# A change to a kernel

A Trainium2 kernel in raw Bass. Each change is traced through the code before it is run; then its result is given, and at the end why.

## The inputs

From the reference program:

~~~python
D_MODEL = 2048
BATCH = 1
SEQ = 256
DEPTH = 2
CHUNK = 64
N_A = max(1, DEPTH // 2)
N_B = DEPTH - N_A
EPS = 1e-6
PLE_DIM = 256
D_FF = 4 * D_MODEL
SSM_EXPAND = 2
D_INNER = SSM_EXPAND * D_MODEL
SSM_HEADDIM = 64
SSM_HEADS = D_INNER // SSM_HEADDIM
SSM_GROUPS = 8
SSM_STATE = 128
CONV_W = 4
GN = SSM_GROUPS * SSM_STATE
CONV_DIM = D_INNER + 2 * GN
IN_PROJ_DIM = D_INNER + CONV_DIM + SSM_HEADS
MLA_HEADS = 16
QK_NOPE = 128
QK_ROPE = 64
QK_HEAD = QK_NOPE + QK_ROPE
V_HEAD = 128
Q_LORA = 512
KV_LORA = 512
ROPE_THETA = 10000.0
Q_BLOCK = 128
kernel_name = 'yoco_mamba2_mla_hybrid'
~~~

The reference program's inputs, by name, type and shape:

~~~text
x: float32 [1, 256, 2048]
p: float32 [2, 1, 256, 256]
positions: int32 [1, 256]
ln_mix: float32 [2, 2048]
ln_mlp: float32 [2, 2048]
mlp_w1: float32 [2, 2048, 8192]
mlp_w2: float32 [2, 8192, 2048]
ple_norm: float32 [2, 2048]
ple_gate_w: float32 [2, 2048, 2048]
ple_proj_w: float32 [2, 256, 2048]
ssm_in_w: float32 [1, 2048, 10304]
ssm_conv_w: float32 [1, 4, 6144]
ssm_conv_b: float32 [1, 6144]
ssm_dt_bias: float32 [1, 64]
ssm_a_log: float32 [1, 64]
ssm_d: float32 [1, 64]
ssm_norm: float32 [1, 4096]
ssm_out_w: float32 [1, 4096, 2048]
kv_in_norm: float32 [2048]
w_dkv: float32 [2048, 512]
ckv_norm: float32 [512]
w_kr: float32 [2048, 64]
w_uk: float32 [512, 2048]
w_uv: float32 [512, 2048]
k_nope_norm: float32 [128]
k_rope_norm: float32 [64]
w_dq: float32 [1, 2048, 512]
cq_norm: float32 [1, 512]
w_uq: float32 [1, 512, 3072]
q_nope_norm: float32 [1, 128]
q_rope_norm: float32 [1, 64]
mla_out_w: float32 [1, 2048, 2048]
~~~

## The kernel

This version passes the check below. Parts that the changes do not touch are left out, as marked.

~~~python
import math
from contextlib import ExitStack, contextmanager
import numpy as np
import concourse.bass as bass
from concourse import mybir
F32, F32R, BF16, I32 = mybir.dt.float32, mybir.dt.float32r, mybir.dt.bfloat16, mybir.dt.int32
ALU, ACT, AX = mybir.AluOpType, mybir.ActivationFunctionType, mybir.AxisListType
P = 128
TOK, NT = 256, 2
D = 2048
KT = D // P
D_FF = 4 * D
PLE = 256
EPS = 1e-6
D_INNER, HEADS, HDIM, GROUPS, STATE, CONV_W = 2 * D, 64, 64, 8, 128, 4
# ... lines 16 to 18 left out
CONV_TILES = (D_INNER + 2 * GN) // P
COL_Z, COL_X, COL_B = 0, D_INNER, 2 * D_INNER
COL_DT = 2 * D_INNER + 2 * GN
MH, NOPE, ROPE, VH, LORA = 16, 128, 64, 128, 512
QH = NOPE + ROPE
HALF = ROPE // 2
QUADS, QUAD = 4, 4
THETA = 10000.0
SCALE = float(QH) ** -0.5
NB = D // 512
# ... lines 29 to 33 left out
Q2 = QUAD * QH - 512
# ... lines 35 to 37 left out
V_MIX, V_MLP, V_PLE, V_KVIN, V_CKV, V_CQ, V_KN, V_QN = 0, 32, 64, 96, 112, 116, 120, 121
V_CONV = 128
V_SSM = 384
V_ROWS = (V_QN + 1, P, (CONV_W + 1) * CONV_TILES - P, D_INNER // P)
DT, DA, NCS, WGT, SKIP = 0, 2, 4, 6, 8
class Walk:
# ... lines 44 to 49 left out
    def tick(self, name):
        k = self.k.get(name, 0)
        self.k[name] = k + 1
        return k
    def now(self, name, less=0):
        return self.at(name, self.k.get(name, 0) - less)
# ... lines 56 to 79 left out
def trunk_kernel(nc, x, p, positions, ln_mix, ln_mlp, mlp_w1, mlp_w2, ple_norm, ple_gate_w, ple_proj_w,
# ... lines 81 to 84 left out
    with ctx:
        def sb(name, shape, dt=F32):
            return ctx.enter_context(nc.sbuf_tensor(name, shape, dt))
        def sem(name):
            return ctx.enter_context(nc.semaphore(name))
        NH = NT * QUAD
        h = sb("h", [P, NT, D])
        xa = sb("xa_hi", [P, KT, TOK], F32R), sb("xa_lo", [P, KT, TOK], F32R)
        ya = sb("ya_hi", [P, KT, TOK], F32R), sb("ya_lo", [P, KT, TOK], F32R)
# ... lines 94 to 96 left out
        ident, upper = sb("ident", [P, P]), sb("upper", [P, P])
        identb = sb("identb", [P, P], BF16)
        amask = sb("amask", [P, 3 * P], BF16)
        vt = sb("vt", [P, 4 * P])
        bc = sb("bc", [P, 5, 64])
        hq = sb("hq", [P, 10, HEADS])
        cos, sin = sb("cos", [P, NT, HALF]), sb("sin", [P, NT, HALF])
# ... lines 104 to 109 left out
        scratch = sb("scratch", [P, SCRATCH])
# ... lines 111 to 122 left out
        late = at[0]
# ... lines 124 to 134 left out
        vrows, pos_f, freq = part(4, P), part(NT), part(HALF)
        ang, turns = part(NT, HALF), part(NT, HALF)
# ... lines 137 to 141 left out
        qf, sqf = part(NT, QUAD * QH), part(NT, QUAD * QH)
        q8, sq8 = (v.rearrange("p t n -> p (t n)").rearrange("p (n d) -> p n d", d=QH) for v in (qf, sqf))
        ktm, vtm = part(NT, 512), part(NT, 512)
# ... lines 145 to 147 left out
        qrp, kr_t = part(NT * QUAD, P), part(TOK)
        prob = [part(3 * P), part(3 * P)]
        prob_t = part(3 * P)
        kr_tm, krp = part(NT, ROPE), part(NT, P)
        krow_t = sqf[0:ROPE, 0, 0:TOK]
        ksq = part(NT, 512)
        bank = [ctx.enter_context(nc.psum_tensor(f"acc{n}", [P, 512], F32)) for n in range(4)]
        acc = {"A": bank[0:2], "B": bank[2:4]}
        tp = ctx.enter_context(nc.psum_tensor("tp", [P, 4, TOK], F32))
        mid = [ctx.enter_context(nc.psum_tensor(f"mid{n}", [P, 512], F32)) for n in range(2)]
        tflat = tp[:, :, :].rearrange("p a b -> p (a b)")
        ttok = tflat.rearrange("p (t n) -> p t n", t=NT)
        tbank = tflat[:, 0:512]
# ... lines 161 to 168 left out
        S = {n: sem(n) for n in (
            "hi",
            "lo",
            "used",
            "ahi",
            "act",
# ... lines 175 to 244 left out
        def _(sp):
# ... lines 246 to 251 left out
            def unit(weight, cols, r0=0):
                v = row_tiles(weight)
                for k in range(KT // 2):
                    load(v[:, bass.ds(r0 + 2 * k, 2), cols])
# ... lines 256 to 260 left out
            def rows(column, vec):
                sp.dma_start(vrows[column % P:column % P + vec.shape[0], column // P], vec)\
                    .then_inc(S["vec"], 16)
# ... lines 264 to 290 left out
            def mlp(layer):
                up, down = mlp_w1[layer], mlp_w2[layer]
                unit(up, c512(0))
                with w.rounds(3, MLP_ROUND) as q:
                    for j in range(1, 4):
                        unit(up, bass.ds(q * D + 512 * j, 512))
                    for n in range(NB):
                        unit(down, c512(512 * n), q * KT)
                    unit(up, bass.ds(q * D + D, 512))
                for j in range(1, 4):
                    unit(up, c512(3 * D + 512 * j))
                for n in range(NB):
                    unit(down, c512(512 * n), 3 * KT)
# ... lines 304 to 315 left out
            def heads(i):
                for col, cols in ((0, 512), (512, Q2)):
                    for k in range(2):
                        load(uq[:, 2 * k:2 * k + 2, bass.ds(i * (QUAD * QH) + col, cols)],
                             lambda v, cols=cols: v[:, :, 0:cols])
# ... lines 321 to 336 left out
        def _(pool):
            w = Walk(pool)
            def own(ins):
                ins.then_inc(S["po"], 1)
                w.tick("po")
                pool.wait_ge(S["po"], w.now("po"))
            values = (-0.5, EPS, 1.0 / D, 1.0 / LORA, 1.0 / NOPE, 1.0 / ROPE)
# ... lines 344 to 349 left out
            pool.affine_select(out=ident[:, :], in_=ident[:, :], compare_op=ALU.not_equal, fill=1.0,
                               base=0, pattern=[[-1, P]], channel_multiplier=1).then_inc(S["setup"], 1)
            pool.affine_select(out=identb[:, :], in_=identb[:, :], compare_op=ALU.not_equal, fill=1.0,
                               base=0, pattern=[[-1, P]], channel_multiplier=1)
            pool.affine_select(out=upper[:, :], in_=upper[:, :], compare_op=ALU.is_ge, fill=0.0,
                               base=0, pattern=[[1, P]], channel_multiplier=-1)
# ... lines 356 to 365 left out
            def stream_root(n):
                pool.wait_ge(S["sums"], (n + 1) * NB)
# ... lines 368 to 372 left out
            pool.wait_ge(S["vt"], 1)
# ... lines 374 to 376 left out
            with w.rounds(GROUPS, {"po": 2}) as i:
# ... lines 378 to 383 left out
                pool.wait_ge(S["tm"], i + NB)
                pool.tensor_copy(bg, bct[:, :, bass.ds(i, 1), :].rearrange("p a o t -> p (a o) t"))
                pool.tensor_copy(hqg, hq[:, :, bass.ds(i * GH, GH)])
                pool.tensor_copy(gng, vt[:, bass.ds(i * 4 + V_SSM, 4)]).then_inc(S["gp"], 1)
# ... lines 388 to 396 left out
            root(small[:, 4:6], ROPE, small[:, 10:12]).then_inc(S["crs"], 1)
# ... lines 398 to 420 left out
            for n in range(NB):
                pool.wait_ge(S["hadd"], HADDS - NB + 1 + n)
                pool.dma_start(o[:, :, c512(512 * n)], h[:, :, c512(512 * n)]).then_inc(S["outd"], 16)
            pool.wait_ge(S["outd"], 16 * NB)
        @block.scalar
        def _(act):
            w = Walk(act)
            def own(ins):
                ins.then_inc(S["ac"], 1)
                w.tick("ac")
                act.wait_ge(S["ac"], w.now("ac"))
# ... lines 432 to 438 left out
            def unit(jobs=None, halves=8, cols=512):
                before = w.k.get("G", 0)
                for n in range(halves):
                    split(cols)
                    for job in (jobs or {}).get(n, ()):
                        job(before)
            def take(dst, pair, signal, func=ACT.Copy, n=None, late=0, root=None):
                def job(before):
                    act.wait_ge(S["used"], w.at("G", before + late))
                    for t in range(NT):
                        scale = 1.0 if n is None else rstd[:, n, t:t + 1]
                        last = act.activation(dst(t), acc[pair][t][:, 0:dst(t).free_size()], func, scale=scale)
                    w.tick(signal)
                    last.then_inc(S[signal], 1)
                return job
            def act_hi(dst, src=None, event=None):
                def job(before=None):
                    name = event or "tm"
                    act.wait_ge(S[name], w.at(name, w.tick(name) + 1))
                    w.tick("ahi")
                    act.activation(dst, tmp[:, :, :] if src is None else src, ACT.Copy)\
                        .then_inc(S["ahi"], 1)
                return job
# ... lines 462 to 469 left out
            def sums(n, blk, event="hadd"):
                def job(before=None):
                    if event == "hadd":
                        act.wait_ge(S["hadd"], w.at("hadd", w.tick("hadd") + 1))
                    squares(lambda t: h[:, t, c512(512 * blk)], lambda t: ssq[:, n, t, blk:blk + 1], "sums")
                return job
            def tiles(dst, blk):
                return dst[0][:, 4 * blk:4 * blk + 4]
            for t in range(NT):
                act.dma_start(h[:, t], x[0, t * P:(t + 1) * P, :]).then_inc(S["xin"], 16)
            for n, v in enumerate((ssm_dt_bias[0], ssm_a_log[0], ssm_d[0], q_rope_norm[0], k_rope_norm)):
                act.dma_start(bc[:, n], v.partition_broadcast(P)).then_inc(S["loads"], 16)
# ... lines 482 to 489 left out
            def take_narrow(dst, pair, late=1):
                def job(before):
                    act.wait_ge(S["used"], before + late)
                    act.activation(dst, acc[pair][0][0:HEADS, 0:TOK], ACT.Copy).then_inc(S["nt"], 1)
                return job
            def rope_sines(before):
                act.wait_ge(S["rope_arg"], 1)
                act.activation(sin[:, :, :], ang, ACT.Sin)
                act.activation(cos[:, :, :], turns, ACT.Sin).then_inc(S["rope"], 1)
                act.wait_ge(S["rs"], 1)
            def softplus(before):
                act.wait_ge(S["dt_x"], 1)
                act.activation(pad[1], pad[1], ACT.Exp)
                act.activation(bc[:, 1], bc[:, 1], ACT.Exp).then_inc(S["dt_e"], 1)
# ... lines 504 to 508 left out
            def rows_out(pair, after_x=False):
                rows = take(lambda t: r_sb[:, t], pair, "xr", n=0)
                def job(before):
                    if after_x:
                        act.wait_ge(S["Tb"], w.at("Tb", w.tick("Tb") + 1))
                    rows(before)
                return job
            def conv_first(taps):
                def job(before=None):
                    act.wait_ge(S["Tc"], w.at("Tc", w.tick("Tc") + 1))
                    if taps is gcv:
                        act.wait_ge(S["gc"], w.at("gc", w.tick("gc") + 1))
                    for j in range(4):
                        last = act.activation(tmp[:, j], tp[:, j], ACT.Identity,
                                              scale=taps[:, CONV_W - 1, j:j + 1],
                                              bias=taps[:, CONV_W, j:j + 1])
                    w.tick("c0")
                    last.then_inc(S["c0"], 1)
                return job
            def conv_silu(dst):
                def job(before=None):
                    act.wait_ge(S["cv"], w.at("cv", w.tick("cv") + 1))
                    w.tick("si")
                    act.activation(dst, tmp[:, :, :], ACT.Silu).then_inc(S["si"], 1)
# ... lines 533 to 540 left out
            def decays(before=None):
                act.wait_ge(S["sg"], w.at("sg", w.tick("sg") + 1))
                w.tick("ex")
                act.activation(dec_all, dec_all, ACT.Exp, scale=-1.0).then_inc(S["ex"], 1)
            def cb_between(before=None):
                act.wait_ge(S["Tcb"], w.at("Tcb", w.tick("Tcb") + 1))
                w.tick("off")
                act.activation(cbo, tflat[:, P:2 * P], ACT.Copy).then_inc(S["off"], 1)
            def y_sums(before=None):
                act.wait_ge(S["yg"], w.at("yg", w.tick("yg") + 1))
# ... lines 551 to 564 left out
            unit(conv_jobs("B", gcv, xs_t))
            unit({3: [gate_z, decays], 4: [cb_between]})
            unit({0: [y_sums], 3: [rows_out("B", True)], 5: [act_hi(tiles(ya, 0))], 6: [conv_first(gcv)],
                  7: [conv_silu(xs_t)]})
            with w.rounds(GROUPS - 2, SSD_ROUND):
                unit({3: [gate_z], 6: [decays]})
                unit({0: [cb_between], 7: [y_sums]})
                unit({3: [act_hi(tiles(ya, 0))], 4: [rows_out("B", True)], 6: [conv_first(gcv)],
# ... lines 573 to 579 stand in the diff
                src = tp[:, :, :]
                def middle(pair, j):
                    return {3: [take(lambda t: r_sb[:, t], pair, "r", ACT.Relu, n)],
                            5: [act_hi(tiles(ya, j), src, "Tu")]}
                unit(first)
                act.wait_ge(S["rs"], n + 1)
                with w.rounds(3, MLP_ROUND):
                    for j in range(4):
                        unit(middle(pp[j % 2], j))
# ... lines 589 to 592 left out
                act.dma_start(p_sb, p[layer, 0].rearrange("(t p) n -> p t n", p=P)).then_inc(S["pin"], 16)
# ... lines 594 to 598 left out
            def gates(layer, pp):
# ... lines 600 to 602 left out
                def gate(j):
                    take_gate = take(lambda t: r_sb[:, t], pp[j % 2], "gs", ACT.Sigmoid, n)
                    def job(before):
                        if layer and j:
                            act.wait_ge(S["hadd"], w.at("hadd", w.tick("hadd") + 1))
                        take_gate(before)
# ... lines 609 to 625 left out
            mlp(0, "BA", {1: [sums(1, 1), act_hi(tiles(xa, 1))], 3: [sums(1, 2), act_hi(tiles(xa, 2))],
                          5: [sums(1, 3), act_hi(tiles(xa, 3))]})
            gates(0, "BA")
            def take_c(dst, pair, col):
                def job(before):
                    act.wait_ge(S["rs"], 4)
                    if pair:
                        take(dst, pair, "ev", n=3)(before)
                        act.wait_ge(S["ev"], w.now("ev"))
                    else:
                        act.wait_ge(S["Tn"], 2)
                        for t in range(NT):
                            last = act.activation(dst(t), tbank[:, t * ROPE:(t + 1) * ROPE], ACT.Copy,
                                                  scale=rstd[:, 3, t:t + 1])
                        last.then_inc(S["kt"], 1)
# ... lines 641 to 646 stand in the diff
            start = w.k["G"]
            split()
            act_hi(tiles(ya, 3))()
            split()
            take_c(lambda t: sq_sb[:, t], "A", 2)(start)
            take_narrow(krow_t, "B")(start)
            split()
# ... lines 654 to 659 stand in the diff
                w.tick("qt")
                act.activation(dst, tp[:, :, :], ACT.Copy, scale=gain).then_inc(S["qt"], 1)
            def exps(j):
                act.wait_ge(S["mx"], w.at("mx", w.tick("mx") + 1))
                b = STAT + 8 * (j % 2)
                act.activation(prob[j % 2][:, 0:P], mid[j % 2][:, 0:P], ACT.Exp, scale=SCALE,
                               bias=small[:, b + 2:b + 3], accum_out=small[:, b + 4:b + 5])
                w.tick("pe")
                act.activation(prob[j % 2][:, P:3 * P], mid[j % 2][:, P:3 * P], ACT.Exp, scale=SCALE,
                               bias=small[:, b + 3:b + 4], accum_out=small[:, b + 5:b + 6])\
                    .then_inc(S["pe"], 1)
            def prob_copy():
# ... lines 672 to 690 stand in the diff
                        bass.ds(i * QUAD + j, 1)
                    act_hi(ya[0][:, head], tflat[:, 512:512 + TOK], "To")()
                steps = (lambda: copied(q_t, vt[:, V_QN:V_QN + 1]), lambda: copied(qr_t, 1.0),
                         lambda: copied(k_t, vt[:, V_KN:V_KN + 1]),
                         lambda: exps(0), lambda: exps(1), prob_copy, lambda: out_hi(0),
                         prob_copy, lambda: exps(2), lambda: out_hi(1),
                         prob_copy, lambda: exps(3), lambda: out_hi(2), prob_copy, lambda: out_hi(3))
                for n, step in enumerate(steps):
# ... lines 699 to 715 stand in the diff
            with w.rounds(QUADS - 1, QUAD_ROUND) as i:
                qa, qb, keys, values = take_heads(w.k["G"] - 2)
                attend(i, {2: [short_split], 3: [short_split, split, qa], 4: [split], 5: [qb, split],
                           6: [keys], 9: [split], 14: [split, split]})
                values()
# ... lines 721 to 723 left out
            unit({3: [sums(4, 0), act_hi(tiles(xa, 0))], 6: [sums(4, 1), act_hi(tiles(xa, 1))]})
            unit({5: [sums(4, 2), act_hi(tiles(xa, 2))]})
            mlp(1, "AB", {5: [sums(4, 3), act_hi(tiles(xa, 3))]})
            gates(1, "AB")
        @block.vector
        def _(dve):
            w = Walk(dve)
            def own(ins):
                ins.then_inc(S["dv"], 1)
                w.tick("dv")
                dve.wait_ge(S["dv"], w.now("dv"))
            def on(event, n=None):
                dve.wait_ge(S[event], w.at(event, w.tick(event) + 1))
# ... lines 737 to 739 left out
            def rest(cols=512):
                g = w.tick("G")
                dve.wait_ge(S["hi"], w.at("G", g + 1))
                dve.tensor_tensor(w_lo[:, g % SPL, :, 0:cols], raw[:, g % RAW, :, 0:cols],
                                  w_hi[:, g % SPL, :, 0:cols].bitcast(F32), ALU.subtract).then_inc(S["lo"], 1)
            def unit(jobs=None, halves=8, cols=512):
                before = w.k.get("G", 0)
                for n in range(halves):
                    rest(cols)
                    for job in (jobs or {}).get(n, ()):
                        job(before)
            def tiles(dst, blk):
                return dst[0][:, 4 * blk:4 * blk + 4], dst[1][:, 4 * blk:4 * blk + 4]
            def lo(dst, src=None):
                def job(before=None):
                    on("ahi")
                    signal(dve.tensor_tensor(dst[1], tmp[:, :, :] if src is None else src,
                                             dst[0].bitcast(F32), ALU.subtract), "act")
                return job
            def gain(col, event="Th"):
                def job(before=None):
                    on(event)
                    g = gng if col is None else vt[:, col:col + 4]
                    signal(dve.tensor_tensor(tmp[:, :, :], tp[:, :, :],
                                             g.unsqueeze(2).to_broadcast([P, 4, TOK]), ALU.mult), "tm")
                return job
            def add(pair, blk, late=0):
                def job(before):
                    dve.wait_ge(S["used"], w.at("G", before + late))
                    for t in range(NT):
                        v = h[:, t, c512(512 * blk)]
                        last = dve.tensor_tensor(v, acc[pair][t][:, :], v, ALU.add)
                    signal(last, "hadd")
# ... lines 773 to 779 stand in the diff
                on("Th")
                if blk == NB - 1:
                    dve.wait_ge(S["act"], 1)
                for m, psum in enumerate(first_psum[blk]):
                    g = vt[:, V_MIX + 4 * blk + 2 * m:V_MIX + 4 * blk + 2 * m + 2]
                    last = dve.tensor_tensor(first_tmp[blk][:, 2 * m:2 * m + 2], psum,
                                             g.unsqueeze(2).to_broadcast([P, 2, TOK]), ALU.mult)
                signal(last, "tm")
            def first_lo(blk):
                lo(tiles(xa, blk), first_tmp[blk])()
            for step, blk in ((first_gain, 0), (first_gain, 1), (first_gain, 2), (first_lo, 0), (first_gain, 3),
# ... lines 791 to 793 left out
            def rope_angles(before):
# ... lines 795 to 810 left out
                dve.tensor_scalar(turns, turns, -1.0, math.pi / 2, ALU.mult, ALU.add).then_inc(S["rope_arg"], 1)
# ... lines 812 to 819 left out
            def dt_log(before):
                dve.wait_ge(S["dt_e"], 1)
                own(dve.tensor_scalar(pad[2], pad[1], 1.0, None, ALU.add))
                dve.tensor_scalar(hq[:, WGT:WGT + 2], pad[2], -1.0, TINY, ALU.add, ALU.add).then_inc(S["dt_u"], 1)
# ... lines 824 to 840 left out
            def conv_taps(taps, lags):
                def job(before=None):
                    if lags[0] == 1:
                        on("c0")
                    for d in lags:
                        for j in range(4):
                            v = tmp[:, j, d:TOK]
                            last = dve.scalar_tensor_tensor(v, tp[:, j, 0:TOK - d],
                                                            taps[:, CONV_W - 1 - d, j:j + 1], v,
                                                            ALU.mult, ALU.add)
                        if d < lags[-1]:
                            own(last)
                    if lags[-1] == CONV_W - 1:
                        signal(last, "cv")
                    else:
                        own(last)
                return job
            def heads(v, kind):
                return hqg[:, kind].unsqueeze(2).to_broadcast([P, GH, HDIM])
            def exponents(before=None):
                on("gp")
                dve.wait_ge(S["csb"], w.at("csb", w.tick("csb")) * (16 * NT) + 16 * NT)
                for b in range(NT):
                    for n in range(GH):
                        last = dve.tensor_scalar(dec[b][:, n], dec[b][:, n], hqg[:, NCS + b, n:n + 1], 0.0,
                                                 ALU.subtract, ALU.max)
                signal(last, "sg")
            def x_dt(before=None):
                on("Tb")
# ... lines 870 to 875 left out
            def decay_cb(before=None):
# ... lines 877 to 885 left out
            def y_gate(before=None):
# ... lines 887 to 895 left out
            def y_norm(before=None):
# ... lines 897 to 902 left out
            def y_lo(before=None):
                lo(tiles(ya, 0))()
            static = taps_t[:, :, D_INNER // P:]
            unit({0: [rope_angles], 3: [dt_row], 5: [dt_log]})
            for n in range(4):
                jobs = {6: [conv_taps(static[:, :, 4 * n:4 * n + 4], (1, 2, 3))]}
                if n == 0:
                    jobs[2] = [dt_sums]
                unit(jobs)
            unit({6: [conv_taps(gcv, (1, 2, 3))]})
            unit({0: [exponents], 3: [x_dt], 6: [decay_cb]})
            unit({0: [y_gate], 2: [y_norm], 5: [y_gain, y_lo], 7: [conv_taps(gcv, (1, 2, 3))]})
            def before_out(job):
                return lambda before: job(before - 8)
            with w.rounds(GROUPS - 2, SSD_ROUND):
                unit({2: [exponents], 5: [add("B", 0, 2)], 6: [x_dt], 7: [add("A", 1, 4)]})
# ... lines 919 to 926 stand in the diff
                def middle(pair, j):
                    def square(before):
                        on("r")
                        signal(dve.tensor_tensor(sq_sb[:, :, :], r_sb[:, :, :], r_sb[:, :, :], ALU.mult), "sq")
                    return {3: [square], 5: [lo(tiles(ya, j), tp[:, :, :])]}
                unit(first)
                with w.rounds(3, MLP_ROUND):
                    for j in range(4):
                        unit(middle(pp[j % 2], j))
                    for j in range(4):
                        unit({3: [add(pp[j % 2], j)]})
                for j in range(4):
                    unit(middle(pp[j % 2], j))
                for j in range(3):
                    jobs = {3: [add(pp[j % 2], j)], 5: [gain(V_PLE + 16 * layer + 4 * j)], 6: [lo(tiles(xa, j))]}
                    if j == 2:
                        jobs[0] = [lo((pt[0][:, :, :], pt[1][:, :, :]), tp[:, 0:2, :])]
                    unit(jobs)
            def gates(layer, pp):
                def gated(j):
                    def job(before):
                        on("gs")
                        if j == 0:
                            dve.wait_ge(S["pj"], 4 * layer + 4)
                        own(dve.tensor_tensor(r_sb[:, :, :], r_sb[:, :, :], prj[:, :, c512(512 * j)], ALU.mult))
                        v = h[:, :, c512(512 * j)]
                        signal(dve.tensor_tensor(v, v, r_sb[:, :, :], ALU.add), "hadd")
# ... lines 954 to 967 left out
            mlp(0, "BA", {0: [lo(tiles(xa, 0))], 1: [gain(V_MLP + 4), add_out(2)], 2: [lo(tiles(xa, 1))],
                          3: [gain(V_MLP + 8), add_out(3)], 4: [lo(tiles(xa, 2))],
                          5: [gain(V_MLP + 12)], 6: [lo(tiles(xa, 3))]})
            gates(0, "BA")
            kv = lambda j: gain(V_KVIN + 4 * j)
            def normalised(v, col, n):
                dve.wait_ge(S["crs"], n)
                for t in range(NT):
                    last = dve.tensor_scalar(v[:, t], v[:, t], small[:, col + t:col + t + 1], None, ALU.mult)
                return last
            def normal_cq(before):
                normalised(r_sb, 6, 1).then_inc(S["cn"], 1)
# ... lines 980 to 989 left out
            rest(Q2)
            normalised(sq_sb, 8, 2).then_inc(S["cn"], 1)
            rest(Q2)
# ... lines 993 to 995 left out
            def rotate(dst, v, cs, sn, a, b):
                dve.tensor_tensor(a, v[0], cs, ALU.mult)
                own(dve.tensor_tensor(b, v[1], sn, ALU.mult))
                own(dve.tensor_tensor(dst[0], a, b, ALU.subtract))
# ... lines 1000 to 1011 stand in the diff
                on("hs")
                dve.tensor_reduce(small[:, 32:40], sq8[:, :, NOPE:QH], AX.X, ALU.add)
                signal(dve.tensor_reduce(small[:, 16:24], sq8[:, :, 0:NOPE], AX.X, ALU.add), "st")
            def q_scaled():
                on("qrs")
                signal(dve.tensor_tensor(qn, qn, small[:, 48:56].unsqueeze(2).to_broadcast([P, NH, NOPE]),
                                         ALU.mult), "qn")
            def k_sums():
                on("hs")
                signal(dve.tensor_reduce(small[:, 24:32].rearrange("p (t n) -> p t n", t=NT),
                                         ksq.rearrange("p t (n d) -> p t n d", d=NOPE), AX.X, ALU.add), "st")
# ... lines 1023 to 1026 left out
            def attend(i, beside):
# ... lines 1028 to 1040 left out
                def out_lo(j):
                    head = slice(i * QUAD + j, i * QUAD + j + 1) if isinstance(i, int) else \
                        bass.ds(i * QUAD + j, 1)
                    lo((ya[0][:, head], ya[1][:, head]), tflat[:, 512:512 + TOK].unsqueeze(1))()
                steps = ((maxima, 0), (maxima, 1), (probabilities, 0), (probabilities, 1), (out_lo, 0), (maxima, 2),
                         (probabilities, 2), (out_lo, 1), (maxima, 3), (probabilities, 3), (out_lo, 2), (out_lo, 3))
                for n, (step, j) in enumerate(steps):
                    for job in beside.get(n, ()):
                        job()
                    step(j)
# ... lines 1051 to 1056 stand in the diff
            q_scaled()
            rest()
            k_scaled()
            rest()
            short_rest = lambda: rest(Q2)
# ... lines 1062 to 1069 left out
            unit({1: [add("B", 1)], 3: [gain(V_MLP + 16)], 4: [lo(tiles(xa, 0))],
                  6: [gain(V_MLP + 20)], 7: [lo(tiles(xa, 1))]})
            unit({3: [add("A", 2)], 5: [gain(V_MLP + 24)], 6: [lo(tiles(xa, 2))]})
            mlp(1, "AB", {3: [add("B", 3)], 5: [gain(V_MLP + 28)], 6: [lo(tiles(xa, 3))]})
            gates(1, "AB")
        @block.tensor
        def _(pe):
            w = Walk(pe)
            def hold(banks, event):
                for b in banks:
                    if b in w.busy:
                        name, k = w.busy[b]
                        pe.wait_ge(S[name], w.at(name, k))
                k = w.tick(event) + 1
                for b in banks:
                    w.busy[b] = event, k
            def on(event):
                pe.wait_ge(S[event], w.at(event + "'", w.tick(event + "'") + 1))
# ... lines 1088 to 1123 left out
            def unit(x, pair, event, jobs=None, need=None):
                hold(pair, event)
                for n in range(8):
                    if need and n % 2 == 0:
                        pe.wait_ge(S["act"], w.at("act", need[n // 2]))
                    chunk(x, 2 * n, pair, n == 0, n == 7)
                    for job in (jobs or {}).get(n, ()):
                        job()
            def flip(src, per, n, m):
                for j in range(n):
                    for t in range(m):
                        last = pe.transpose(per(j, t), src(j, t), ident[:, :])
# ... lines 1136 to 1138 left out
            def turn_h(blk, updates):
                def job():
                    if updates:
                        pe.wait_ge(S["hadd"], updates)
                    hold("T", "act")
                    flip(lambda j, t: h[:, t, 512 * blk + P * j:512 * blk + P * j + P], feature, 4, NT)\
# ... lines 1145 to 1155 stand in the diff
                    hold("T", "act")
                else:
# ... lines 1158 to 1164 stand in the diff
                hold("T", "dt_w")
                for t in range(NT):
                    pe.matmul(tbank[:, t * HEADS:(t + 1) * HEADS], upper[:, :], hq[:, DA + t], start=True, stop=True)
                pe.matmul(tbank[:, NT * HEADS:(NT + 1) * HEADS], upper[:, P - 1:P].to_broadcast([P, P]),
                          hq[:, DA], start=True, stop=True).then_inc(S["Tcs"], 1)
            def turn_rows():
                on("xr")
                hold("T", "cv")
                flip(lambda j, t: r_sb[:, t, P * j:P * j + P], feature, 4, NT).then_inc(S["Tc"], 1)
            def turn_back():
                on("si")
                hold("T", "xd")
                flip(lambda j, t: xs_t[:, j, t * P:t * P + P], lambda j, t: ttok[:, t, P * j:P * j + P], 4, NT)\
                    .then_inc(S["Tb"], 1)
# ... lines 1179 to 1184 left out
            def c_b():
# ... lines 1186 to 1189 left out
            def y_products():
# ... lines 1191 to 1197 left out
            def turn_y():
# ... lines 1199 to 1201 left out
            def out_piece(jobs, pairs):
                pe.wait_ge(S["act"], w.now("act"))
                for n in range(NB):
                    hold(pairs[n % 2], "hadd")
                    for k in range(2):
                        chunk(ya, 2 * k, pairs[n % 2], k == 0, k == 1)
                        for job in jobs.get(2 * n + k, ()):
                            job()
            pe.wait_ge(S["setup"], 2)
            unit(xa, "B", "xr", {1: [lambda: turn_narrow(dt_t, "dt_x")]})
            for n in range(3):
# ... lines 1213 to 1215 left out
                unit(xa, "AB"[n % 2], "xr", jobs)
            unit(xa, "B", "xr", {1: [turn_rows]})
            w.skip("si'", 4)
            unit(xa, "A", "sz", {1: [turn_rows]})
            unit(xa, "B", "xr", {0: [turn_back], 1: [c_b], 4: [y_products]})
            unit(xa, "A", "sz", {1: [turn_y], 3: [turn_rows]})
            with w.rounds(GROUPS - 2, SSD_ROUND):
# ... lines 1223 to 1234 stand in the diff
                    flip(lambda j, t: sq_sb[:, t, P * j:P * j + P], feature, 4, NT).then_inc(S["Tu"], 1)
                def turn_p():
                    pe.wait_ge(S["pin"], 16 * (layer + 1))
# ... lines 1238 to 1244 stand in the diff
                    unit(ya, pp[0], "hadd", {1: [turn_middle]}, needs(3))
                    for j in range(1, 4):
                        unit(ya, pp[j % 2], "hadd")
                    unit(xa, pp[0], "r")
                for j in range(1, 4):
                    unit(xa, pp[j % 2], "r", {1: [turn_middle]})
                unit(ya, pp[0], "hadd", {1: [turn_middle]}, needs(3))
                unit(ya, pp[1], "hadd", {1: [turn_h(0, base + 1)]})
                unit(ya, pp[0], "hadd", {1: [turn_h(1, base + 2)], 4: [turn_p]})
                unit(ya, pp[1], "hadd", {1: [turn_h(2, base + 3)]})
                c = w.k["act"]
                pe.wait_ge(S["act"], c - 1)
                for n in range(NB):
                    hold(pp[n % 2], "pj")
                    chunk(pt, 0, pp[n % 2], True, True)
                    if n == 1:
                        turn_h(3, base + 4)()
# ... lines 1262 to 1272 stand in the diff
                    pe.wait_ge(S["cn"], n + 1)
# ... lines 1274 to 1280 stand in the diff
                for n, (x, pair, tile, cols) in enumerate(((ya, "A", 12, 512), (ya, "B", 12, Q2),
                                                           (xa, "A", 4, 512), (xa, "B", 4, 512))):
                    for k in range(2):
                        if k == 0:
                            hold(pair, "ev")
                        chunk(x, tile + 2 * k, pair, k == 0, k == 1, cols)
                        yield
            def fill(chunks, n=1):
                for _ in range(n):
                    next(chunks)
            chunks = heads()
            fill(chunks)
            turn_narrow(krow_t, "kt")
            fill(chunks)
            turn_c(1)()
# ... lines 1296 to 1306 stand in the diff
                def beside():
                    fill(chunks, next(plan))
                k4 = ktm.rearrange("p t (n d) -> p t n d", d=NOPE)
                q4 = qf.rearrange("p t (n d) -> p t n d", d=QH)
                r4 = qrp.rearrange("p (t n) d -> p t n d", t=NT)
                for src, event in ((q4[:, :, :, 0:NOPE], "qn"), (r4, "qrot"), (k4, "kn")):
                    on(event)
                    hold("TU", "qt")
                    flip(lambda j, t: src[:, t, j], feature, QUAD, NT).then_inc(S["Tq"], 1)
                    beside()
                def scores(j):
                    if j >= 2:
                        pe.wait_ge(S["pe"], w.now("pe", 1 - j))
                    if j == 0:
                        pe.wait_ge(S["qt"], w.now("qt"))
# ... lines 1322 to 1334 left out
                def weigh(j):
                    if j == 0:
                        pe.wait_ge(S["ev"], w.at("ev", taken_out))
                    pe.wait_ge(S["ptc"], w.now("ptc"))
# ... lines 1339 to 1360 left out
            def out_rows(tiles):
                for pair in "AB":
                    if tiles[0] == 0:
                        hold(pair, "hadd")
                    for k in tiles:
                        chunk(ya, k, pair, k == 0, k == KT - 2)
                        yield
            attend(out_rows(range(0, KT - QUAD, 2)), (1, 1, 1, 1, 1, 1, 1, 1, 1, 3))
            pe.wait_ge(S["act"], w.k["act"])
# ... lines 1370 to 1376 stand in the diff
        "w_dq", "cq_norm", "w_uq", "q_nope_norm", "q_rope_norm", "mla_out_w"]
def kernel(**inputs):
    import concourse.bacc as _bacc
    from concourse.bass_utils import run_bass_kernel_spmd as _run
# ... lines 1381 to 1386 left out
    out = nc.dram_tensor("out_0", (1, TOK, D), F32, kind="ExternalOutput").ap()
# ... lines 1388 to 1390 left out
~~~

## The check

Each version is built for the chip and then run in the instruction-level simulator with its race detector on. The run must end, and the outputs must be finite and agree with the reference within bounds. A version can fail by a data race, a semaphore race, a deadlock, NaN or inf, wrong values, a read of memory that it has not written, or a refusal by the build. The simulator fills memory that was never written with NaN and refuses most reads of bytes that still belong to an earlier tile. The race detector takes semaphore waits and drains, with what follows from them, as order. Queue order serves between TensorE's matmuls and transposes, except in the row-tile case below; on another engine it does not order a compute instruction's write after an earlier compute instruction's read, whatever the distance. It also counts as data races, when nothing orders them, two engines on one PSUM bank and 32-partition quadrant, reads included; two matmuls from different row tiles of one tiling mode into one bank and quadrant; and two Pool instructions in which different Q7 cores both read or both write the same 16 partitions, the cores being counted from each operand's start partition. A wait on an engine's compute instruction covers its earlier compute instructions. Most reads of SBUF or PSUM bytes last written under another tensor's name are refused, padding included.

## Change 1, to the kernel above

~~~diff
--- before.py
+++ after.py
@@ -573,7 +573,7 @@
                       7: [conv_silu(xs_t)]})
             unit({3: [gate_z, decays], 4: [cb_between]})
             w.skip("hadd", 4)
-            unit({0: [y_sums], 3: [act_hi(tiles(ya, 0))],
+            unit({0: [y_sums], 2: [act_hi(tiles(ya, 0))],
                   7: [sums(1, 0), act_hi(tiles(xa, 0))]})
             def mlp(layer, pp, first):
                 n = 1 + 3 * layer
@@ -641,6 +641,19 @@
                         act.wait_ge(S["kt"], 1)
                     squares(dst, lambda t: small[:, col + t:col + t + 1], "csq")
                 return job
+            def take_heads(start):
+                jobs = (take(lambda t: qf[:, t, 0:512], "A", "ev", late=2),
+                        take(lambda t: qf[:, t, 512:512 + Q2], "B", "ev", late=4),
+                        take(lambda t: ktm[:, t], "A", "ev", late=6), take(lambda t: vtm[:, t], "B", "ev", late=8))
+                qa, qb, keys, values = [lambda job=job: job(start) for job in jobs]
+                def squared(job, dst, src):
+                    def both():
+                        job()
+                        act.wait_ge(S["ev"], w.now("ev"))
+                        w.tick("hs")
+                        act.activation(dst, src, ACT.Square).then_inc(S["hs"], 1)
+                    return both
+                return qa, squared(qb, sqf, qf), squared(keys, ksq, ktm), values
             unit({0: [act_hi(tiles(xa, 0))], 2: [act_hi(tiles(xa, 1))],
                   3: [take_c(lambda t: r_sb[:, t], "B", 0)],
                   4: [act_hi(tiles(xa, 2))], 6: [act_hi(tiles(xa, 3))]})
@@ -654,6 +667,8 @@
             split(Q2)
             take_c(lambda t: kr_tm[:, t], None, 4)(start)
             split(Q2)
+            qa, qb, keys, values = take_heads(start + 1)
+            qa()
             act_hi(tiles(xa, 1))()
             def copied(dst, gain):
                 act.wait_ge(S["Tq"], w.at("Tq", w.tick("Tq") + 1))
@@ -672,19 +687,6 @@
                 act.wait_ge(S["Tpt"], w.at("Tpt", w.tick("Tpt") + 1))
                 w.tick("ptc")
                 act.activation(prob_t, tflat[:, 0:3 * P], ACT.Copy).then_inc(S["ptc"], 1)
-            def take_heads(start):
-                jobs = (take(lambda t: qf[:, t, 0:512], "A", "ev", late=2),
-                        take(lambda t: qf[:, t, 512:512 + Q2], "B", "ev", late=4),
-                        take(lambda t: ktm[:, t], "A", "ev", late=6), take(lambda t: vtm[:, t], "B", "ev", late=8))
-                qa, qb, keys, values = [lambda job=job: job(start) for job in jobs]
-                def squared(job, dst, src):
-                    def both():
-                        job()
-                        act.wait_ge(S["ev"], w.now("ev"))
-                        w.tick("hs")
-                        act.activation(dst, src, ACT.Square).then_inc(S["hs"], 1)
-                    return both
-                return qa, squared(qb, sqf, qf), squared(keys, ksq, ktm), values
             def attend(i, beside):
                 def out_hi(j):
                     head = slice(i * QUAD + j, i * QUAD + j + 1) if isinstance(i, int) else \
@@ -699,17 +701,15 @@
                     for job in beside.get(n, ()):
                         job()
                     step()
-            qa, qb, keys, values = take_heads(start + 1)
-            qa()
             split()
             split()
             qb()
-            act.wait_ge(S["Tkr"], 1)
-            act.activation(kr_t, tflat[:, 0:TOK], ACT.Copy).then_inc(S["krt"], 1)
             split()
             split()
             keys()
             values()
+            act.wait_ge(S["Tkr"], 1)
+            act.activation(kr_t, tflat[:, 0:TOK], ACT.Copy).then_inc(S["krt"], 1)
             split()
             split()
             short_split = lambda: split(Q2)
@@ -773,7 +773,7 @@
                 return job
             on("Tv")
             for n, cols in enumerate(V_ROWS):
-                last = dve.tensor_copy(vt[:, P * n:P * n + cols], tbank[:, P * n:P * n + cols])
+                last = dve.tensor_copy(vt[:, P * n:P * n + cols], bank[0][:, P * n:P * n + cols])
             last.then_inc(S["vt"], 1)
             dve.wait_ge(S["vt"], 1)
             def first_gain(blk):
@@ -919,8 +919,8 @@
                 unit({1: [before_out(add("B", 2, 6))], 2: [decay_cb],
                       3: [before_out(add("A", 3, 8))], 5: [y_gate]})
                 unit({0: [y_norm], 2: [y_gain], 3: [y_lo], 7: [conv_taps(gcv, (1, 2, 3))]})
-            unit({1: [exponents], 3: [x_dt], 5: [add("B", 0, 2)], 6: [decay_cb], 7: [add("A", 1, 4)]})
-            unit({0: [y_gate], 1: [before_out(add("B", 2, 6))], 2: [y_norm],
+            unit({0: [x_dt], 1: [exponents], 4: [decay_cb], 5: [add("B", 0, 2)], 7: [add("A", 1, 4), y_gate]})
+            unit({0: [y_norm], 1: [before_out(add("B", 2, 6))],
                   3: [y_gain, y_lo, before_out(add("A", 3, 8))],
                   5: [add("B", 0, 2)], 7: [gain(V_MLP), add("A", 1, 4)]})
             def mlp(layer, pp, first):
@@ -1000,12 +1000,6 @@
                 dve.tensor_tensor(a, v[1], cs, ALU.mult)
                 own(dve.tensor_tensor(b, v[0], sn, ALU.mult))
                 return dve.tensor_tensor(dst[1], a, b, ALU.add)
-            own(normalised(kr_tm, 10, 3))
-            own(dve.tensor_tensor(kr_tm, kr_tm, bc[:, 4].unsqueeze(1).to_broadcast([P, NT, ROPE]), ALU.mult))
-            two = lambda v: (v[:, :, 0:HALF], v[:, :, HALF:ROPE])
-            pad_a, pad_b = ksq[:, 0, 0:NT * HALF], ksq[:, 1, 0:NT * HALF]
-            pad_a, pad_b = (v.rearrange("p (a b) -> p a b", a=NT) for v in (pad_a, pad_b))
-            rotate(two(krp), two(kr_tm), cos[:, :, :], sin[:, :, :], pad_a, pad_b).then_inc(S["cn"], 1)
             qn = q8[:, :, 0:NOPE]
             k8 = ktm.rearrange("p t n -> p (t n)").rearrange("p (n d) -> p n d", d=NOPE)
             def q_sums():
@@ -1051,6 +1045,12 @@
             rest()
             rest()
             q_sums()
+            own(normalised(kr_tm, 10, 3))
+            own(dve.tensor_tensor(kr_tm, kr_tm, bc[:, 4].unsqueeze(1).to_broadcast([P, NT, ROPE]), ALU.mult))
+            two = lambda v: (v[:, :, 0:HALF], v[:, :, HALF:ROPE])
+            pad_a, pad_b = prob[0][:, 0:NT * HALF], prob[0][:, NT * HALF:2 * NT * HALF]
+            pad_a, pad_b = (v.rearrange("p (a b) -> p a b", a=NT) for v in (pad_a, pad_b))
+            rotate(two(krp), two(kr_tm), cos[:, :, :], sin[:, :, :], pad_a, pad_b).then_inc(S["cn"], 1)
             rest()
             rest()
             k_sums()
@@ -1145,11 +1145,6 @@
                         .then_inc(S["Th"], 1)
                 return job
             pe.wait_ge(S["setup"], 1)
-            pe.wait_ge(S["vec"], 16 * 12)
-            hold("T", "vt")
-            for n, cols in enumerate(V_ROWS):
-                last = pe.transpose(tbank[:, n * P:n * P + cols], vrows[0:cols, n], ident[0:cols, 0:cols])
-            last.then_inc(S["Tv"], 1)
             pe.wait_ge(S["xin"], 16 * NT)
             for blk in range(NB):
                 if blk == 0:
@@ -1158,7 +1153,14 @@
                     w.skip("act")
                 src = lambda j, t: h[:, t, 512 * blk + P * j:512 * blk + P * j + P]
                 dst = lambda j, t: first_psum[blk][j // 2][:, j % 2, t * P:t * P + P]
+                if blk == NB - 1:
+                    pe.wait_ge(S["vt"], 1)
                 flip(src, dst, 4, NT).then_inc(S["Th"], 1)
+                if blk == 0:
+                    pe.wait_ge(S["vec"], 16 * 12)
+                    for n, cols in enumerate(V_ROWS):
+                        last = pe.transpose(bank[0][:, n * P:n * P + cols], vrows[0:cols, n], ident[0:cols, 0:cols])
+                    last.then_inc(S["Tv"], 1)
             narrow_chunk(xa, "A", 1)
             def cumulative():
                 pe.wait_ge(S["dt_a"], 1)
@@ -1223,12 +1225,12 @@
                 out_piece({1: [turn_back], 4: [c_b]}, "BA")
                 unit(xa, "B", "xr", {0: [y_products], 6: [turn_y]})
                 unit(xa, "A", "sz", {2: [turn_rows]})
-            out_piece({0: [turn_back], 1: [c_b], 4: [y_products],
-                       7: [turn_y]}, "BA")
-            out_piece({3: [turn_h(0, 29)], 5: [turn_h(1, 30)], 7: [turn_h(2, 31)]}, "BA")
+            turn_back()
+            out_piece({1: [c_b], 3: [y_products], 6: [turn_y]}, "BA")
+            out_piece({3: [turn_h(0, 29)], 6: [turn_h(1, 30)]}, "BA")
             def needs(posted):
                 return [w.k["act"] - posted + 1 + n for n in range(4)]
-            def mlp(layer, pp, last_turn):
+            def mlp(layer, pp, turns, posted):
                 def turn_middle():
                     on("sq")
                     hold("T", "act")
@@ -1238,7 +1240,7 @@
                     hold("T", "act")
                     flip(lambda j, t: p_sb[:, t, P * j:P * j + P], feature, 2, NT).then_inc(S["Tp"], 1)
                 base = 32 + 24 * layer + 12
-                unit(xa, pp[0], "r", {1: [last_turn]}, needs(3))
+                unit(xa, pp[0], "r", turns, needs(posted))
                 with w.rounds(3, MLP_ROUND):
                     for j in range(1, 4):
                         unit(xa, pp[j % 2], "r", {1: [turn_middle]})
@@ -1262,11 +1264,11 @@
                 jobs = lambda n, slot: {slot: [turn_h(n, base + 5 + n)]} if layer == 0 else {}
                 unit(xa, pp[0], "gs", None, [c - 3, c - 2, c, c + 1])
                 for n in range(3):
-                    unit(xa, pp[(n + 1) % 2], "gs", jobs(n, 2))
+                    unit(xa, pp[(n + 1) % 2], "gs", jobs(n, 3))
                 w.skip("hadd", NB)
                 return base
-            base = mlp(0, "BA", turn_h(3, 32))
-            unit(ya, "B", "ev", {2: [turn_h(3, base + 8)], 4: [turn_h(0, 0)], 6: [turn_h(1, 0)]}, needs(3))
+            base = mlp(0, "BA", {0: [turn_h(2, 31)], 2: [turn_h(3, 32)]}, 2)
+            unit(ya, "B", "ev", {3: [turn_h(3, base + 8)], 5: [turn_h(0, 0)], 7: [turn_h(1, 0)]}, needs(3))
             def turn_c(n):
                 def job():
                     src = (r_sb, sq_sb)[n]
@@ -1274,7 +1276,7 @@
                     hold("T", "act")
                     flip(lambda j, t: src[:, t, P * j:P * j + P], feature, 4, NT).then_inc(S["Th"], 1)
                 return job
-            unit(xa, "A", "ev", {0: [turn_h(2, 0)], 2: [turn_h(3, 0)], 6: [turn_c(0)]}, needs(2))
+            unit(xa, "A", "ev", {1: [turn_h(2, 0)], 3: [turn_h(3, 0)], 6: [turn_c(0)]}, needs(2))
             narrow_chunk(xa, "B")
             pe.wait_ge(S["act"], w.k["act"])
             def heads(jobs=None):
@@ -1296,11 +1298,10 @@
             c_kv = w.k["act"]
             fill(chunks, 2)
             pe.wait_ge(S["act"], c_kv)
-            fill(chunks)
+            fill(chunks, 4)
             pe.wait_ge(S["cn"], 3)
             hold("T", "krt")
             flip(lambda j, t: krp[:, t], lambda j, t: tflat[:, t * P:t * P + P], 1, NT).then_inc(S["Tkr"], 1)
-            fill(chunks, 3)
             pe.wait_ge(S["krt"], 1)
             def attend(chunks, plan):
                 plan, taken_out = iter(plan), w.k["ev"]
@@ -1370,7 +1371,7 @@
             fill(out_rows(range(KT - QUAD, KT, 2)), QUAD)
             unit(ya, "A", "hadd", {2: [turn_h(0, 53)], 5: [turn_h(1, 54)]})
             unit(ya, "B", "hadd", {1: [turn_h(2, 55)]})
-            mlp(1, "AB", turn_h(3, 56))
+            mlp(1, "AB", {1: [turn_h(3, 56)]}, 3)
 _INS = ["x", "p", "positions", "ln_mix", "ln_mlp", "mlp_w1", "mlp_w2", "ple_norm", "ple_gate_w", "ple_proj_w",
         "ssm_in_w", "ssm_conv_w", "ssm_conv_b", "ssm_dt_bias", "ssm_a_log", "ssm_d", "ssm_norm", "ssm_out_w",
         "kv_in_norm", "w_dkv", "ckv_norm", "w_kr", "w_uk", "w_uv", "k_nope_norm", "k_rope_norm",
~~~

### Trace

1. Hunks, in order.
- ACT, last SSD unit: `act_hi(tiles(ya, 0))` moves from half 2's successor, key 3, to key 2. It touches semaphores `tm` and `ahi`.
- ACT: `take_heads` is defined earlier and `qa()` runs before `act_hi(tiles(xa, 1))`. It touches `qf`, `ev`, `used`.
- ACT: the `Tkr` wait and `kr_t` copy move after `keys()` and `values()`.
- DVE: `vt` is copied from `bank[0]` instead of `tbank`.
- DVE, last two SSD units: `x_dt`, `exponents`, `decay_cb`, `y_gate`, `y_norm` are re-slotted.
- DVE: the `kr_tm` rotation moves after `q_sums()`, and its pads move from `ksq` to `prob[0]`.
- PE: the V_ROWS transposes go into `bank[0]` after block 0's flip, with a `vt` wait before block 3.
- - PE: `turn_back`, `y_products`, `turn_y` and several `turn_h` move; `mlp` takes `turns, posted`.
- PE: `fill(chunks, 4)` precedes the `cn` wait.

2. The first hunk, ACT side. ACT's `unit` runs `split(cols)` for half n and then the jobs of half n. Let the last SSD unit start at G = g. ACT runs split g and `y_sums`, then split g+1, then split g+2, then `act_hi(tiles(ya, 0))`. That job does `act.wait_ge(S[name], w.at(name, w.tick(name) + 1))` with `name` equal to "tm". Split g+3 is issued only after this wait and the activation.

3. Which `tm` value is awaited? ACT consumes 4 for the first blocks, 1 for group 0, and 1 in each of the `GROUPS - 2` = 6 rounds, so the last group waits for `tm` ≥ 12. Pool's `pool.wait_ge(S["tm"], i + NB)` agrees: NB = 4 plus one per group. On DVE the same count gives 4 + 1 + 6 = 11 before the last group, so the 12th `tm` is the last group's `y_gain`. The body of `y_gain` is not printed, but that Pool count fits it being the one `tm` of a group.

4. Where does DVE run that `y_gain`? The new last unit is `unit({0: [y_norm], 1: [before_out(add("B", 2, 6))], 3: [y_gain, y_lo, before_out(add("A", 3, 8))],` and so on. DVE's `unit` runs `rest(cols)` for half n before the jobs of half n. So `y_gain` follows `rest` of g+3, which does `dve.wait_ge(S["hi"], w.at("G", g + 1))`, that is, it needs the split of G = g+3.

5. Could ACT and DVE be out of step, so that split g+3 is already done? After group 0 each engine has three units per round of `w.rounds(GROUPS - 2, SSD_ROUND)` and then two units. Both use `before` for exact chunk counts: DVE's `add("B", 0, 2)` waits for the two chunks of the B piece, and ACT's later `take_heads(start + 1)` with `late=2` waits for exactly the two A chunks. Both streams therefore count the same G as PE. In the rounds the pairing is ACT key 3 against DVE key 2 for `y_gain`; in group 0 it is 5 against 5; in the last unit it was 3 against 3. Equal or earlier on DVE is admissible; DVE key 3 against ACT key 2 is not.

6. Can another instruction raise `tm` to 12 or `hi` past g+3? `tm` is raised by DVE's gains, and the next one after `y_gain` is `gain(V_MLP)` at half 7, later still. `hi` counts splits, and they are on ACT's in-order stream behind the blocked `act_hi`. The body of `split` is left out, but no printed line raises `hi` elsewhere. The cycle is: ACT `act_hi` waits for `tm` 12; DVE `y_gain` stands behind `rest(g+3)`; that waits for `hi`; split g+3 stands behind `act_hi`. It holds on every schedule.

7. Is this unit reached? The preceding new order is run for a hang of its own. PE does `turn_back()`, needing `cv` and `si` from the previous unit. Then `c_b` follows chunk 1, with DVE `x_dt` at half 0. ACT `decays` at half 3 needs `exponents`, now at half 1. `cb_between` at ACT half 4 needs `c_b`, and DVE `decay_cb` at half 4 needs those two. `y_products` follows chunk 3. DVE's adds at 5 and 7 release the pairs for chunks 4 and 6, and `y_gate` follows at 7. ACT `y_sums` at half 0 of the last unit releases `y_norm`, and `turn_y` follows chunk 6. PE then has used 7 chunks, and split g (the 9th) needs a ring depth of 2 at least; the old order already needed more, as `y_norm` sat at half 2 with 8 chunks used. The unit is reached.

8. The V_ROWS hunk. The widths are 122, 128, 112 and 32, so columns reach 384 + 32 = 416 of 512 in one bank. DVE copies after `on("Tv")`, and PE waits `vt` before block 3. Whether block 1 or 2 uses `bank[0]` depends on `first_psum`, which is left out. PE needs nothing of DVE before that wait, so no cycle arises here.

9. The head hunks. `heads()` yields 8 times: 1 + 1 + 2 + 4 = 8, so `fill` does not exhaust it. Keys chunks hold A on `ev` 3 (`qa`) and values chunks hold B on `ev` 4 (`qb`). DVE issues `cn` 3 before its next two `rest` calls, and PE needs both before `Tkr`; ACT's `keys` and `values` wait only for chunks PE has already issued. That order closes.

10. The pads. `prob[0]` is 384 wide and the pads take columns 0:64 and 64:128, viewed as [P, 2, 32], written by DVE before DVE reads them. `exps(0)` writes `prob[0]` only after `mx`, which DVE raises later. Whether hidden Pool lines touch `prob` is not shown. `keys()` may now write `ksq` freely, since the pads left it.

11. MLP turns. `turn_h(2, 31)` at half 0 serves DVE `gain(V_MLP + 8)` at half 3, and ACT's `act_hi(tiles(xa, 2))` is also at 3; `needs(2)` counts the two posted turns. These are sound in slot order, unlike step 4.

12. Weighing: the unseen `first_psum` and scratch layout leave possible races, but the cycle of steps 2 to 6 is certain whichever way those lines read. The expected result is that ACT and DVE stop in the last SSD group, PE then stalls on `act`, and the run never ends.

Verdict before the run: it deadlocks (chance of passing: 4 in 100).

### Result

The version failed with a data race.

~~~text
RaceCondition: Single-core race (core 0)
READ(scratch) without proper synchronization with prior op WRITE(scratch) which is Pool instruction #125, but this READ is only synchronized with Pool instructions through #123.
Prior Instruction I-2203 :  PL TensorCopy out=[dt.float32@scratch_set+9088:[[9200, 128], [1, 80]]] in=[dt.float32@hq_set:R[Pool_tmp_2208][[640, 128], [64, 10], [1, 8]]] 
Current Instruction I-5563 : DVE TensorTensor wait:S[Tb]>=8 out=[dt.float32@scratch_set+6144:[[9200, 128], [1, 512]]] in=[dt.float32@tp_set:[[1024, 128], [1, 512]], dt.float32@scratch_set+9088:[[9200, 128], [1, 8], [0, 64]]] op=AluOpType.mult 
~~~

## Trying a fix

The message's Pool TensorCopy #125 copies `hq` into `hqg`, ten rows of 8 heads. The DVE TensorTensor waiting for `Tb` >= 8 is the last group's `x_dt`, which reads 8 values of `hqg` 64 times over. Only `exponents` waits for `gp`; the change puts `x_dt` at half 0, before it. Running `exponents` first at half 1 supplies that wait and leaves `csb` where it was. Two hidden faults share the next unit. Steps 2 to 6 hold: `y_gain` belongs at half 2. Also, `turn_y` now precedes the old piece's last chunk, which still reads `ya`, so `Tyt` alone no longer frees `ya` for `act_hi`. Putting `add("A", 3, 8)` ahead of `y_gain` makes `tm` carry the `used` wait over all 8 chunks.

~~~diff
--- before.py
+++ after.py
@@ -920,7 +920,7 @@
                       3: [before_out(add("A", 3, 8))], 5: [y_gate]})
                 unit({0: [y_norm], 2: [y_gain], 3: [y_lo], 7: [conv_taps(gcv, (1, 2, 3))]})
-            unit({0: [x_dt], 1: [exponents], 4: [decay_cb], 5: [add("B", 0, 2)], 7: [add("A", 1, 4), y_gate]})
+            unit({1: [exponents, x_dt], 4: [decay_cb], 5: [add("B", 0, 2)], 7: [add("A", 1, 4), y_gate]})
             unit({0: [y_norm], 1: [before_out(add("B", 2, 6))],
-                  3: [y_gain, y_lo, before_out(add("A", 3, 8))],
+                  2: [before_out(add("A", 3, 8)), y_gain, y_lo],
                   5: [add("B", 0, 2)], 7: [gain(V_MLP), add("A", 1, 4)]})
             def mlp(layer, pp, first):
~~~

`x_dt` now follows the `gp` wait, and `c_b` can still follow chunk 1. At half 2 `y_gain` needs no split behind ACT's `act_hi`. The early add needs only chunk 7, which follows `turn_y` and needs nothing later from DVE; all `hadd` counts keep their order. The remaining risk is in parts the run had not reached: the `prob[0]` pads, the moved head jobs and left-out buffer layouts. A pass is more likely than not. Chance of passing: 77 in 100.

The patched version passed the check.

The run confirms the race gone; the patched version was not run on a chip. The patch cures it, giving up `x_dt` at half 0: it now also waits for `csb`, which it does not need. The deadlock cure follows from the printed slots, but no run tested it alone. The fault claimed on `ya` guesses at the left-out body of `split`, whose waits may already give that order, so the moved add may be more than needed.

## Why change 1 failed

The deciding rule, from the check, is that a read of another engine's output needs a wait that covers the write. The copy of `hqg` is announced by `gp`, which Pool posts on the following copy, `gng`. Before the change the last group ran `exponents` at half 1 and `x_dt` at half 3, so the wait in `exponents` covered both.

For the second fault the rule is that an engine's queue is in order: a wait must not stand ahead of an instruction that its own signal depends on. Before the change split g+3 stood ahead of ACT's `tm` wait.

The Trainium skill's architecture overview agrees that engines run in parallel and meet only through semaphores, so a chip could read the previous group's values (not run).

The trace in hindsight. Step 7 went wrong. It took "DVE `x_dt` at half 0" and `exponents` "now at half 1" and tested that order only for a hang, assuming that each moved job keeps the waits it needs. The printed body of `exponents` begins with `on("gp")`, while `x_dt` shows `on("Tb")`, and `heads` returns a view of `hqg`. Listing what the `gp` wait protected would have shown the early read. Step 1 also lists `exponents` as re-slotted, and step 7 says "now at half 1", but it was at half 1 before; `x_dt` alone passed it, from half 3 to half 0.

The cycle of steps 2 to 6 follows from the printed slots. No run shows it, since the race lies one unit earlier; so step 12 ranked wrongly, and "The unit is reached" in step 7 overlooked the earlier failure. The patched version does not have that cycle: it leaves `act_hi` at key 2 and moves `y_gain` to half 2, where it needs only split g+2, which ACT runs before its wait.

To carry over. When a change swaps jobs on one engine, list the waits inside the job that used to come first and check that every job now ahead of it still has, itself or through another wait, each one that covers what it reads from another engine. A wait that it does not depend on, such as `csb` for `x_dt`, need not come first.
